# A change to a kernel

A Trainium2 kernel in raw Bass. Each change is traced through the code before it is run; then its result is given, and at the end why.

## The inputs

From the reference program:

~~~python
D_MODEL = 1024
BATCH = 1
SEQ = 512
DEPTH = 2
CHUNK = 64
SB_HEADS = 4
SB_HEAD_DIM = 64
SB_BLOCK = 128
GDN_HEADS = 4
GDN_HEAD_DIM = 128
GDN_CONV = 4
SC_WIDTH = 256
SC_CONV = 3
D_FF = 2816
PLE_DIM = 256
LN_EPS = 1e-5
NORM_EPS = 1e-6
ALPHA = (2 * DEPTH) ** 0.25
BETA = (8 * DEPTH) ** -0.25
SB_WIDTH = SB_HEADS * SB_HEAD_DIM
GDN_WIDTH = GDN_HEADS * GDN_HEAD_DIM
MIX_WIDTH = SB_WIDTH + GDN_WIDTH + SC_WIDTH
OFF_SB = 3 * SB_WIDTH
OFF_GDN_QKV = OFF_SB + 3 * GDN_WIDTH
OFF_GDN_Z = OFF_GDN_QKV + GDN_WIDTH
OFF_GDN_A = OFF_GDN_Z + GDN_HEADS
OFF_GDN_B = OFF_GDN_A + GDN_HEADS
IN_COLS = OFF_GDN_B + 3 * SC_WIDTH
HEAD_DIM = 128
N_MEM_TOK = 256
MEM_HEADS = 4
MEM_W = MEM_HEADS * HEAD_DIM
A_GROUPS = ((128, 1), (512, 4), (2048, 16))
N_A_GROUPS = len(A_GROUPS)
A_HEADS = 8
A_W = A_HEADS * HEAD_DIM
B_Q_HEADS = 8
B_KV_HEADS = 2
B_GROUP = B_Q_HEADS // B_KV_HEADS
B_W = B_Q_HEADS * HEAD_DIM
B_KV_W = B_KV_HEADS * HEAD_DIM
MIX_W = A_W
BRANCH_W = MIX_W + MEM_W
def setup_inputs(seed=0):
    out = dict(first_inputs(seed))
    for name, value in second_inputs(seed + 1).items():
        if name != "x":
            out[name + "_2"] = value
    return out
def setup_inputs(seed=0):
    import zlib
    import numpy as np
    out = dict(_drawn_inputs(seed))
    spreads = {}
    factors = {'gdn_norm_w': 8.0,
     'ple_b_gate': 8.0,
     'norm_g_2': 8.0,
     'mem_norm_g_2': 8.0,
     'mem_qn_g_2': 8.0,
     'mem_kn_g_2': 8.0,
     'qn_a_2': 8.0,
     'kn_a_2': 8.0,
     'qn_b_2': 8.0,
     'kn_b_2': 8.0}
    for name, (base, spread) in spreads.items():
        noise = np.random.default_rng([zlib.crc32(name.encode()), seed]).standard_normal(out[name].shape)
        drawn = base * np.exp(spread * noise) if base else spread * noise
        out[name] = __import__('jax').numpy.asarray(drawn.astype(out[name].dtype))
    for name, factor in factors.items():
        out[name] = (out[name] * factor).astype(out[name].dtype)
    return out
~~~

## The kernel

This version passes the check below. Parts that the changes do not touch are left out, as marked.

~~~python
from collections import namedtuple
from contextlib import ExitStack, contextmanager
import numpy as np
import concourse.bass as bass
from concourse import mybir
P = 128
S = 512
D = 1024
DC = D // P
DEPTH = 2
FF = 2816
FFC = FF // P
HEADS = 4
# ... lines 14 to 17 left out
NT = S // P
RING = 4
UNIT = 1024
MIX_TILES = 28
N_MEM = 256
# ... lines 23 to 50 left out
M_ONES, M_IDENT, M_UPPER, M_SUFFIX, M_DIAG, M_LEVEL = range(6)
LEVELS = 7
N_MAT = M_LEVEL + LEVELS
STEPS = LEVELS * NT
# ... lines 55 to 74 left out
    at, u = {}, 0
# ... lines 76 to 85 left out
BASE = unit_bases()
def build(nc, T):
    g = Chip()
    with ExitStack() as ctx:
        at = [(nc.sbuf_base + 31) // 32 * 32]
# ... lines 91 to 97 left out
        g.raw, _ = place("raw", (P, RING, UNIT), F32)
        g.wh, _ = place("w_hi", (P, RING, UNIT), F32R)
        g.wl, _ = place("w_lo", (P, RING, UNIT), F32R)
        g.Y, _ = place("Y", (P, DC, S), F32)
        g.XH, _ = place("x_hi", (P, DC, S), F32R)
        g.XL, _ = place("x_lo", (P, DC, S), F32R)
        g.T, _ = place("T", (P, 7, S), F32)
        g.vec, _ = place("vec", (P, N_VEC), F32)
        g.mat, _ = place("mat", (P, N_MAT, P), F32)
        g.small, _ = place("small", (P, 16, 16), F32)
        arena = at[0]
        g.HH, _ = place("h_hi", (P, FFC, S), F32R)
        g.HL, _ = place("h_lo", (P, FFC, S), F32R)
        assert at[0] <= nc.sbuf_usable_end, (at[0], nc.sbuf_usable_end)
        end = at[0]
        def over(name, shape, dt, kib):
            t, off = place(name, shape, dt, arena + kib * 1024)
            assert off + int(np.prod(shape[1:])) * (2 if dt == BF16 else 4) <= end, name
            return t
        g.CV = over("conv_qkv", (P, 12, S), F32, 0)
        g.PR = over("proj_rest", (P, 16, S), F32, 24)
        g.AB = over("ab", (P, S), F32, 56)
# ... lines 120 to 123 left out
        g.E = over("delta_e", (P, 4, S), F32, 40)
        g.DD = over("delta_d", (P, 4, S), F32, 48)
        g.XS = over("delta_x", (P, 2, S), F32, 56)
# ... lines 127 to 132 left out
        g.VN = over("delta_vnew", (P, S), F32, 36)
        g.TM = over("delta_tmp", (P, S), F32, 38)
# ... lines 135 to 140 stand in the diff
        g.MASK = over("masks", (P, 2304), BF16, 72)
        g.ROPE = over("rope", (P, 2, S), F32, 77)
        g.RS = over("rstd", (P, 2, S), F32, 81)
        g.MT = over("mem_tmp", (P, 4, N_MEM), F32, 81)
# ... lines 145 to 148 left out
        g.MH = over("mem_hi", (P, DC, N_MEM), F32R, 56)
        g.ML = over("mem_lo", (P, DC, N_MEM), F32R, 64)
        g.MK = over("mem_k", (P, 4, N_MEM), F32, 48)
        g.MV = over("mem_v", (P, 2, S), F32, 52)
# ... lines 153 to 157 left out
        g.ps = ctx.enter_context(nc.psum_tensor("ps", [P, 8, S], F32))
# ... lines 159 to 173 stand in the diff
        block = ctx.enter_context(nc.Block())
# ... lines 175 to 179 left out
Unit = namedtuple("Unit", "kind u t r mid")
Sum = namedtuple("Sum", "r width")
Group = namedtuple("Group", "e0 n k")
R_MEM, E_MEM, ARENA_LANDED = (0, 56), (0, 48), (5, 7)
# ... lines 184 to 187 left out
    u0, r0 = BASE["AB"][i], R_MEM[i]
# ... lines 189 to 192 left out
        mid = groups.pop(0) if t >= 2 and groups else None
# ... lines 194 to 202 left out
    for half in range(2):
# ... lines 204 to 236 left out
        mid = groups.pop(0) if t in (0, 3, 5, 7) else None
        ops += [Unit("b_q", u + 4 + t, t, R_B + 2 + t, mid), groups.pop(0), Sum(R_B + 2 + t, S)]
    for t in range(12):
        mid = groups.pop(0) if groups else None
# ... lines 241 to 264 left out
ATT_WIDTH = {"mem": N_MEM, "a": 768, "b": S}
# ... lines 266 to 283 left out
SB_OFF = (0, 512, 1024, 896)
# ... lines 285 to 287 left out
SUMS = DC - 1
HALF = S // 2
HALVES = (slice(0, HALF), slice(HALF, S))
LAST = DC - 1
# ... lines 292 to 295 left out
EARLY_AT = [sum(early(m) for m in range(n)) for n in range(9)]
# ... lines 297 to 299 left out
Y_TAIL = EARLY_AT[8]
# ... lines 301 to 304 left out
def summed(n, j, half=0):
    return SUM_AT[n] + j + 1 + (half if j in late(n) else 0)
def squared(n, j, half=0):
    return SQ_AT[n] + j + 1 + (half * len(late(n)) if j in late(n) else 0)
def stat(n, half, which):
    return 4 * n + 2 * half + which + 1
def by_half(n, half, j):
    return 16 * n + 8 * half + j + 1
def x_split(q, half, j):
# ... lines 314 to 326 stand in the diff
    s = g.s
# ... lines 328 to 346 left out
    for j in range(DC):
        sp.wait_ge(s.y_done, Y_TAIL + 8 + j + 1)
        sp.dma_start(T["out"][:, j, :], g.Y[:, j, :]).then_inc(s.out_landed, 16)
    sp.wait_ge(s.out_landed, 16 * DC)
def pool_program(nc, pool, g, T):
# ... lines 352 to 358 stand in the diff
            loops = (u1 - u) // RING if u % RING == 0 else 0
# ... lines 360 to 367 left out
    at = 0
    for m in range(DEPTH):
        low_many(at, BASE[f"mixout{m}"] + RING)
        at = BASE[f"mixout{m}"] + RING
# ... lines 372 to 378 left out
def act_program(nc, act, g, T):
    s, ps, flat = g.s, g.ps, g.flat
    link = Link(act, s.act_link)
    fn = nc.scalar.activation
    eps_ffn, eps_ln, eps_rms, one = (g.small[:, 15, k:k + 1] for k in range(4))
    def vec(name, k, n=1):
        return g.vec[:, VEC[name][0] + k:VEC[name][0] + k + n]
    def log_exp_tables():
        act.preload_act_table_set("natural_log_exp_and_others")
    def hi(u0, i=0):
        k = u0 % RING
        if u0 >= N_UNITS:
            return
        act.wait_ge(g.raw_landed[k], i * 16 + 16 * (u0 // RING + 1))
        if u0 >= RING:
            act.wait_ge(s.unit_done, i * RING + (u0 - RING + 1))
        fn(g.wh[:, k, :], g.raw[:, k, :], ACT.Copy).then_inc(s.hi_ready, 1)
# ... lines 396 to 405 left out
    def square(n, j, half=None):
        cols = slice(0, S) if half is None else HALVES[half]
# ... lines 408 to 413 left out
        fn(g.T[:, 2 + j % 2, cols], g.Y[:, j, cols], ACT.Square).then_inc(s.sq_done, 1)
    def inv_sqrt(out, src, scale, eps, sem):
# ... lines 416 to 427 stand in the diff
        units = list(units)
        def next_unit():
            if units:
                hi(units.pop(0))
# ... lines 432 to 442 left out
        deviation(n, 0, eps)
# ... lines 444 to 458 stand in the diff
                        next_unit()
# ... lines 460 to 464 left out
                    if j == 6:
                        deviation(n, 1, eps)
                    if j == 7:
                        next_unit()
# ... lines 469 to 479 stand in the diff
        with act.Fori(0, FFC // 2) as i:
            for k in range(2):
                act.wait_ge(s.unit_done, i * 4 + (u0 + 2 * k + 1))
# ... lines 483 to 509 left out
    def mixer(m):
        u0 = BASE[f"mix{m}"]
# ... lines 512 to 569 left out
        for n in range(NT):
            act.wait_ge(s.kt_done, 4 * m + n + 1)
            for h in range(HEADS):
                ins = fn(g.KD[:, n, h * P:(h + 1) * P], ps[:, 4 + n % 2, h * P:(h + 1) * P], ACT.Copy,
                         scale=g.small[:, 6, 4 * n + h:4 * n + h + 1])
# ... lines 575 to 582 left out
        for e in range(m * (STEPS - NT), (m + 1) * (STEPS - NT)):
            j = e - m * (STEPS - NT) + NT
            act.wait_ge(s.xmat_done, m * STEPS + j + 1)
# ... lines 586 to 591 stand in the diff
                o = g.CV[:, 0:4, n * P:(n + 1) * P]
# ... lines 593 to 613 left out
    def ple(l):
        n, u0 = 4 * l + 3, BASE[f"ple{l}"]
# ... lines 616 to 620 left out
        for j in range(early(n)):
            if j == 4:
                if l == 1:
                    memory_squares(0)
                hi(u0 + 9)
            act.wait_ge(s.unit_done, max(gate_unit(u0, j), u0 + 3) + 1)
            if j >= 2:
                act.wait_ge(s.y_done, y_early(n, j - 2))
# ... lines 629 to 634 stand in the diff
                log_exp_tables()
# ... lines 636 to 638 left out
        def gate(j, half):
# ... lines 640 to 645 left out
            link(fn(out, ps[:, LATE_BANK[3][j, half], 0:HALF], ACT.Exp, scale=-1.0,
                    bias=g.small[:, 12, 8 * l + j:8 * l + j + 1]))
# ... lines 648 to 651 left out
    def qk_square(r, src, width=S):
        act.wait_ge(s.qraw_done, r + 1)
        if r >= 2:
            act.wait_ge(s.qss_mm, r - 1)
        fn(g.T[:, r % 2, 0:width], src, ACT.Square).then_inc(s.qsq_done, 1)
    def qk_rstd(r, width=S):
# ... lines 658 to 662 left out
    def group(op):
# ... lines 664 to 671 left out
        if k < n:
            e = e0 + k
            kind, _, _ = att_kind(e)
            width = ATT_WIDTH[kind]
# ... lines 676 to 687 left out
    def memory_split(i):
        act.wait_ge(s.mem_stat, i + 1)
        inv_sqrt(g.MT[:, 3, :], ps[:, (3, 0)[i], 0:N_MEM], 1.0 / D, eps_rms, s.mem_std)
        for j in range(DC):
            act.wait_ge(s.mem_rms, 8 * i + j + 1)
            fn(g.MH[:, j, :], g.MT[:, 1 + j % 2, :], ACT.Copy).then_inc(s.memhi_done, 1)
# ... lines 694 to 716 stand in the diff
        if t < 12:
            act.wait_ge(s.gate_done, 12 * i + t + 1)
            fn(g.G[:, t, :], g.G[:, t, :], ACT.Silu).then_inc(s.silu_g_done, 1)
# ... lines 720 to 748 left out
    def tail(i):
        u0 = BASE["AB"][i] + (U_A, U_B)[i] - 12
# ... lines 751 to 756 left out
        if i == 0:
            act.wait_ge(s.olo_done, 12)
            act.dma_start(g.MEM[:, :, :], T["mem_t"]).then_inc(s.arena_landed, 16)
            act.dma_start(g.ROPE[:, :, :], T["rope_b"]).then_inc(s.arena_landed, 16)
        for v in range(4, 12):
# ... lines 762 to 770 stand in the diff
    for j in range(DC):
        fn(g.XH[:, j, :], g.Y[:, j, :], ACT.Copy).then_inc(s.xhi_done, 1)
# ... lines 773 to 784 left out
def dve_program(nc, dve, g, T):
    s, ps, flat = g.s, g.ps, g.flat
    link = Link(dve, s.dve_link)
    v = nc.vector
    ones, ident, upper = g.mat[:, M_ONES, :], g.mat[:, M_IDENT, :], g.mat[:, M_UPPER, :]
    def vec(name, k, n=1):
        return g.vec[:, VEC[name][0] + k:VEC[name][0] + k + n]
# ... lines 792 to 799 left out
    def add_up(acc, sq, j, sem, count):
        if j == 0:
            v.tensor_copy(acc, sq).then_inc(sem, 1)
        else:
            v.tensor_tensor(acc, acc, sq, ALU.add).then_inc(sem, 1)
        dve.wait_ge(sem, count)
    def sum_y(n, j, half=None):
        cols = slice(0, S) if half is None else HALVES[half]
# ... lines 808 to 811 left out
        add_up(g.T[:, 0, cols], g.Y[:, j, cols], j, s.ysum_done, summed(n, j, half or 0))
    def sum_sq(n, j, half=None):
# ... lines 814 to 829 stand in the diff
            for j in late(n)[:-1]:
                sum_y(n, j, half)
            if half == 0:
# ... lines 833 to 874 stand in the diff
            for k in range(2):
                j = bass.ds(i * 2 + k, 1)
                dve.wait_ge(s.silu_done, i * 2 + (FFC * c + k + 1))
                dve.wait_ge(s.unit_done, i * 4 + (u0 + 2 * k + 2))
# ... lines 879 to 886 left out
        def write(j, half=None):
# ... lines 888 to 911 left out
    def mixer(m):
        u0 = BASE[f"mix{m}"]
# ... lines 914 to 1034 left out
        for j in range(STEPS):
# ... lines 1036 to 1041 left out
            if j < NT:
                dve.wait_ge(s.xmat_done, m * STEPS + j + 1)
                v.tensor_tensor(heads(g.E[:, k, :]), over_heads(ident), heads(ps[:, k, :]), ALU.subtract)\
                    .then_inc(s.e_done, 1)
            else:
# ... lines 1047 to 1054 stand in the diff
                cols = slice((n - 1) * P, n * P)
                o = g.CV[:, 0:4, cols]
# ... lines 1057 to 1092 left out
        def write(j, half=None):
# ... lines 1094 to 1104 left out
        def write_late(j, half):
# ... lines 1106 to 1111 left out
    def ple(l):
        n = 4 * l + 3
        for k in range(2):
            dve.wait_ge(s.ph_done, 2 * l + k + 1)
# ... lines 1116 to 1122 stand in the diff
        for j in range(early(n)):
            if j >= 4:
# ... lines 1125 to 1136 left out
                memory_sums(0)
            if l == 1 and j == 4:
# ... lines 1139 to 1150 stand in the diff
            v.tensor_tensor(lo[:, j, cols], temp[j % 2], hi[:, j, cols], ALU.subtract).then_inc(sem_lo, 1)
        for j in range(DC):
            if j >= 2:
                dve.wait_ge(sem_lo, lo0 + j - 1)
            v.scalar_tensor_tensor(out=temp[j % 2], in0=src[:, j, cols], scalar=vec(gain[0], gain[1] + j), in1=rstd,
                                   op0=ALU.mult, op1=ALU.mult).then_inc(sem, 1)
            if j >= 1:
                rest(j - 1)
        rest(DC - 1)
# ... lines 1160 to 1167 left out
    def qk_raw(r, u, out, bank, width=S):
        dve.wait_ge(s.unit_done, u + 1)
        v.tensor_copy(out, ps[:, bank, 0:width]).then_inc(s.qraw_done, 1)
    def qk_apply(r, x, gain, width=S, rope=None):
        dve.wait_ge(s.qrs_done, r + 1)
        ins = v.scalar_tensor_tensor(out=x, in0=x, scalar=gain, in1=g.RS[:, r % 2, 0:width], op0=ALU.mult,
                                     op1=ALU.mult)
# ... lines 1175 to 1189 left out
        kind, hd, c = att_kind(e)
# ... lines 1191 to 1193 left out
    def group(op):
        e0, n, k = op
        e = e0 + k
        if k < n:
            kind, _, c = att_kind(e)
            width = ATT_WIDTH[kind]
# ... lines 1200 to 1208 left out
        if k >= 2:
            kind, _, _ = att_kind(e - 2)
            dve.wait_ge(s.o_mm2, e - 1)
            v.tensor_copy(out_of(e - 2), ps[:, 5, 256:384] if kind == "a" else ps[:, 7, 0:P]).then_inc(s.o_done, 1)
        if k < n:
# ... lines 1214 to 1234 stand in the diff
            i = r // 56
            qk_apply(r, x, vec("mem_k" if width == N_MEM else "mem_q", i), width)
        elif r < R_MEM[1]:
# ... lines 1238 to 1283 left out
    def tail(i):
        u0 = BASE["AB"][i] + (U_A, U_B)[i] - 12
        for t in range(0 if i else EARLY, 13):
            finish(i, t)
        for half in range(2):
# ... lines 1289 to 1294 stand in the diff
    v.memset(g.small[:, 15, 0:1], 4 * LN_EPS).then_inc(s.gated_done, 1)
    v.memset(g.small[:, 15, 1:2], LN_EPS).then_inc(s.consts_done, 1)
    v.memset(g.small[:, 15, 2:3], EPS).then_inc(s.consts_done, 1)
# ... lines 1298 to 1304 stand in the diff
    for l in range(DEPTH):
# ... lines 1306 to 1313 left out
def pe_program(nc, pe, g, T):
    s, ps, flat = g.s, g.ps, g.flat
    mm = nc.tensor.matmul
    ones, ident = g.mat[:, M_ONES, :], g.mat[:, M_IDENT, :]
    def weight(u):
        return g.wh[:, u % RING, :], g.wl[:, u % RING, :]
    def tile(u0, i, out, xh, xl, mid=()):
        wh, wl = weight(u0)
        pe.wait_ge(s.lo_ready, i * RING + (u0 + 1))
        for kc in range(DC):
            if kc == DC // 2:
                for op in mid:
                    item(op)
            c = slice(kc * P, (kc + 1) * P)
            mm(out, wh[:, c], xh[:, kc, :], start=kc == 0, stop=False)
            mm(out, wh[:, c], xl[:, kc, :], start=False, stop=False)
            ins = mm(out, wl[:, c], xh[:, kc, :], start=False, stop=kc == DC - 1)
        ins.then_inc(s.unit_done, 1)
# ... lines 1332 to 1372 left out
    def out_phase(v0, chunks, hi, lo, ready, halves=2):
        per = chunks // 2
        for half in range(halves):
# ... lines 1376 to 1406 left out
        wh, wl = weight(u)
        cols = HALVES[half]
# ... lines 1409 to 1416 left out
    def out_tiles(u0, n):
# ... lines 1418 to 1435 left out
        for q in range(3 * FFC, 4 * FFC):
            ins = block(q, ps[:, LATE_BANK[0][7, 1], 0:HALF], HALVES[1])
            if q % DC == DC - 1:
                ins.then_inc(s.unit_done, 1)
            if q == 9 * DC - 1:
# ... lines 1441 to 1467 stand in the diff
        mm(ps[:, bank, 0:N_MEM], ones, g.MT[:, 0, :], start=True, stop=False)
        mm(ps[:, bank, 0:N_MEM], ones, g.MT[:, 1 + SUMS % 2, :], start=False, stop=True).then_inc(s.mem_stat, 1)
    def ffn(c, n):
        u0, v0 = BASE[f"in{c}"], BASE[f"out{c}"]
        done = 3 if c else 1
        banks = (0, 2, 1, 3)
# ... lines 1474 to 1486 left out
    def mixer(m):
        u0 = BASE[f"mix{m}"]
# ... lines 1489 to 1585 left out
        def join_x(j):
# ... lines 1587 to 1590 left out
            for h in range(HEADS):
# ... lines 1592 to 1594 left out
                else:
                    ins = nc.tensor.transpose(ps[:, k, c], g.C[:, j % 2, c], ident)
            ins.then_inc(s.xmat_done, 1)
        def join_y(j):
# ... lines 1599 to 1616 stand in the diff
        def out_chunk(t, kc, first=False, last=False):
            wh, wl = weight(v0 + t)
            c, out = slice(kc * P, (kc + 1) * P), ps[:, OUT_BANK[t], :]
# ... lines 1620 to 1682 left out
    def ple(l):
        n, u0 = 4 * l + 3, BASE[f"ple{l}"]
# ... lines 1685 to 1705 left out
        if l == 1:
            pe.wait_ge(s.mem_std, 1)
        for j in late(n):
            half_tile(ps[:, LATE_BANK[3][j, 0], 0:HALF], gate_unit(u0, j), 0, s.late_mm)
        pe.wait_ge(s.y_done, y_early(n, 5))
# ... lines 1711 to 1717 stand in the diff
            if kk == kks // 2:
                for op in mid:
                    item(op)
            kc = v * kks + kk
            w = slice(kk * width, (kk + 1) * width)
            first, last = kc == 0, kc == DC - 1
# ... lines 1724 to 1730 stand in the diff
        ins.then_inc(s.unit_done, 1)
    flat_t = g.T[:, :, :].rearrange("p a b -> p (a b)")
    tokens = [slice(c, S, 4) for c in range(NT)]
    natural = [slice(c * P, (c + 1) * P) for c in range(NT)]
    def scores(e):
        kind, hd, c = att_kind(e)
# ... lines 1737 to 1745 left out
        kind, hd, c = att_kind(e)
# ... lines 1747 to 1752 left out
    def group(op):
# ... lines 1754 to 1782 left out
        if k < n:
            e = e0 + k
            kind, hd, _ = att_kind(e)
            pe.wait_ge(s.qk_done, R_A + 6 * (hd + 1) if kind == "a" else
                       R_B + 3 + hd if kind == "b" else R_MEM[e // 48] + 5 + hd)
            if kind == "a":
                pe.wait_ge(s.p_done, E_A)
                pe.wait_ge(s.smax_done, e)
            elif e >= 2:
                pe.wait_ge(s.p_done, e - 1)
            for q, key, at, width in scores(e):
# ... lines 1794 to 1825 stand in the diff
        else:
            r, width = op
# ... lines 1828 to 1830 left out
            mm(ps[:, 2, 0:width], ones, g.T[:, r % 2, 0:width], start=True, stop=True).then_inc(s.qss_mm, 1)
    def attend(i):
# ... lines 1833 to 1838 stand in the diff
            elif op.kind == "a_v":
                grp, half = op.t % 12 // 4, op.t // 12
# ... lines 1841 to 1853 stand in the diff
                    pe.wait_ge(s.gate_done, 12 * i + op.t - 1)
                tile(op.u, 0, ps[:, op.t % 2, :], g.XH, g.XL, op.mid)
# ... lines 1856 to 1864 left out
    def tail(i):
        u0 = BASE["AB"][i] + (U_A, U_B)[i] - 12
        pe.wait_ge(s.o_done, N_TILES_ATT[i])
# ... lines 1868 to 1874 stand in the diff
        ffn(2 * l, 4 * l)
# ... lines 1876 to 1894 left out
        for half in range(2):
# ... lines 1896 to 1911 left out
        proj = x["ple_w_proj"][l].reshape(2, P, 2, 4, P).transpose(2, 1, 3, 0, 4).reshape(2, P, UNIT)
# ... lines 1913 to 1921 left out
    for half in range(2):
        for grp in range(3):
# ... lines 1924 to 1999 left out
    T = {k: nc.dram_tensor("in_" + k, a.shape, mybir.dt.from_np(a.dtype), kind="ExternalInput").ap()
         for k, a in arrays.items()}
# ... lines 2002 to 2005 left out
~~~

## The check

Each version is built for the chip and then run in the instruction-level simulator with its race detector on. The run must end, and the outputs must be finite and agree with the reference within bounds. A version can fail by a data race, a semaphore race, a deadlock, NaN or inf, wrong values, a read of memory that it has not written, or a refusal by the build. The simulator fills memory that was never written with NaN and refuses most reads of bytes that still belong to an earlier tile.

## Change 1, to the kernel above

~~~diff
--- before.py
+++ after.py
@@ -135,6 +135,7 @@
         g.PT_ = over("ple_p", (P, 2, S), F32, 0)
         g.PH = over("ple_hi", (P, 2, S), F32R, 4)
         g.PL = over("ple_lo", (P, 2, S), F32R, 8)
+        g.PP = over("ple_proj", (P, 2, S), F32, 12)
         g.VV = over("v_tok", (P, 3, 4, S), F32, 0)
         g.QR = over("qk", (P, 2, 6, S), F32, 24)
         g.O = over("o", (P, 12, S), F32, 48)
@@ -159,15 +160,15 @@
         g.flat = g.ps[:, :, :].rearrange("p b n -> p (b n)")
         names = """x_landed const_landed arena_landed hi_ready lo_ready unit_done consts_done
             silu_done gated_done hhi_done hlo_done y_done ylate_done late_mm ysum_done sq_done sqsum_done stat_done
-            var_done std_done norm_done x_done xhi_done xlo_done mean_sq rsq_done rsum_done rstat_done mem_sq mem_sum mem_stat mem_std mem_rms dve_link act_link out_landed
+            var_done std_done centre_done norm_done x_done xhi_done xlo_done mean_sq rsq_done rsum_done xsum_done mem_sq mem_sum mem_stat mem_std mem_rms dve_link act_link out_landed
             ph_done pl_done sig_done proj_evac cvs_done z_done
             sbvt_done sbv_copied z_mm zs_done ln_done sp_done suf_done arg_done att_done sbo_done
             mixsrc_done mixhi_done mixlo_done qksq_done ss_done ssr_done qkn_done
             ab_t gates_in gates_out g_done gcol_mm gcol_done ug_done gb_mm eg_done kd_in kd_out egc_done
-            dec_in dec_out kk_mm m_done kt_done kd_done vt_done vb_done c_done xmat_done xcopy_done ymat_done
+            dec_in dec_out kk_mm m_done kt_done kd_done vt_done vb_done c_done xmat_done xcopy_done ymat_done turn_done dcopy_done
             e_done qdec_done ks_done r_done vn_mm vn_done o_mm o_copied ds_mm s_done osq_done oss_mm osr_done
             memhi_done memlo_done qraw_done qsq_done qss_mm qrs_done qk_done vcopy_done
-            s_mm smax_done p_done pn_done pt_mm ptc_done o_mm2 o_done gate_done silu_g_done gout_done ohi_done olo_done
+            s_mm smax_done p_done pn_done pt_mm ptc_done o_mm2 o_done gate_done silu_g_done gout_done ohi_done olo_done proj_copied
             rms_done""".split()
         g.s = namedtuple("Semaphores", names)(*(ctx.enter_context(nc.semaphore(n)) for n in names))
         g.raw_landed = [ctx.enter_context(nc.semaphore(f"raw_landed{i}")) for i in range(RING)]
@@ -314,13 +315,32 @@
     return j + 1 if q == 0 else 8 + 16 * (q - 1) + 8 * half + j + 1
 LATE_BANK = {0: {(7, 0): 7, (7, 1): 3}, 1: {(6, 0): 7, (7, 0): 4, (6, 1): 3, (7, 1): 5},
              3: {(6, 0): 2, (7, 0): 3, (6, 1): 4, (7, 1): 5}}
-STAT_BANK = {0: ((4, 5), (6, 7)), 1: ((6, 1), (7, 4)), 3: ((3, 2), (6, 7))}
+STAT_BANK = {0: (4, 7), 1: (6, 3), 3: (6, 4)}
+SLOT_BANK = {0: (5, 6), 1: (4, 7), 3: (7, 3)}
 def norm_kind(n):
     return n % 4 if n % 2 else 0
+def norm_bank(g, n, half):
+    b = STAT_BANK[norm_kind(n)][half]
+    return g.ps[:, b, 0:HALF], g.ps[:, b, HALF:S]
+def norm_slot(g, n, j):
+    return g.ps[:, SLOT_BANK[norm_kind(n)][j % 2], 0:HALF]
 X_SPLIT = 8 + 16 * 7
 X_PARTS = (HALVES, (slice(0, S),))
-MEM_BANK = ((0, 4), (0, 6))
-X_BANK = ((3, 6), (4,))
+X_EARLY = (0, 4)
+SQUARE_SLOTS = ((2, 3, 4, 0, 1), (2, 3, 4))
+VALUE_BANK = ((1, 5), (6, 7))
+def rms_bank(g, i, part):
+    if i == 0:
+        return g.ps[:, 2, HALVES[part]], norm_bank(g, 7, part)[1], (norm_slot(g, 7, 0), norm_slot(g, 7, 1))
+    return g.ps[:, 2, :], g.ps[:, 3, :], (g.ps[:, 4, :], g.ps[:, 5, :])
+def key_out(g, i, t):
+    return g.ps[:, 0, t * N_MEM:(t + 1) * N_MEM] if i == 0 else g.ps[:, t, 0:N_MEM]
+def rms_square(g, i, part, j):
+    return g.T[:, SQUARE_SLOTS[i][j % len(SQUARE_SLOTS[i])], X_PARTS[i][part]]
+def rsq(i, part, j):
+    return 16 * i + 8 * part + j + 1
+def rsum(i, part, j):
+    return 16 * i + 8 * part + j + 1 if i == 0 else 16 + j - 2
 def gate_unit(u0, j):
     return u0 + j + (0, 0, 0, 1, 2, 2, 2, 2)[j]
 def sync_program(nc, sp, g, T):
@@ -352,7 +372,9 @@
     s = g.s
     def low(k, ready):
         pool.wait_ge(s.hi_ready, ready)
-        pool.tensor_tensor(g.wl[:, k, :], g.raw[:, k, :], g.wh[:, k, :], ALU.subtract).then_inc(s.lo_ready, 1)
+        for part in (slice(0, UNIT // 2), slice(UNIT // 2, UNIT)):
+            ins = pool.tensor_tensor(g.wl[:, k, part], g.raw[:, k, part], g.wh[:, k, part], ALU.subtract)
+        ins.then_inc(s.lo_ready, 1)
     def low_many(u0, u1):
         u = u0
         while u < u1:
@@ -416,12 +438,22 @@
         link(fn(out, src, ACT.Ln, scale=scale, bias=eps))
         fn(out, out, ACT.Exp, scale=-0.5).then_inc(sem, 1)
     def mean_square(n, half):
-        act.wait_ge(s.stat_done, stat(n, half, 0))
-        fn(g.T[:, 0, HALVES[half]], ps[:, STAT_BANK[norm_kind(n)][half][0], 0:HALF], ACT.Square, scale=1.0 / D)\
-            .then_inc(s.mean_sq, 1)
+        act.wait_ge(s.stat_done, stat(n, half, 1))
+        total, _ = norm_bank(g, n, half)
+        fn(g.T[:, 0, HALVES[half]], total, ACT.Square, scale=1.0 / D).then_inc(s.mean_sq, 1)
     def deviation(n, half, eps):
         act.wait_ge(s.var_done, 2 * n + half + 1)
-        inv_sqrt(g.T[:, 5, HALVES[half]], g.T[:, 6, HALVES[half]], 1.0, eps, s.std_done)
+        _, rstd = norm_bank(g, n, half)
+        log = g.T[:, 5, HALVES[half]]
+        link(fn(log, g.T[:, 6, HALVES[half]], ACT.Ln, bias=eps))
+        act.wait_ge(s.centre_done, by_half(n, half, 1))
+        fn(rstd, log, ACT.Exp, scale=-0.5).then_inc(s.std_done, 1)
+    def x_rstd(i, part):
+        total, rstd, _ = rms_bank(g, i, part)
+        log = g.T[:, 5, X_PARTS[i][part]]
+        act.wait_ge(s.rsum_done, rsum(i, part, DC - 1))
+        link(fn(log, total, ACT.Ln, scale=1.0 / D, bias=eps_rms))
+        fn(rstd, log, ACT.Exp, scale=-0.5).then_inc(s.std_done, 1)
     def norm(n, eps, units, gates=None, middle=None):
         if n == 0:
             act.wait_ge(s.const_landed, 32)
@@ -444,15 +476,19 @@
         for half in range(2):
             cols = HALVES[half]
             for j in range(DC):
+                z, shift = norm_slot(g, n, j), vec("ln_b", 8 * n + j)
                 act.wait_ge(s.norm_done, by_half(n, half, j))
-                fn(g.Y[:, j, cols], g.Y[:, j, cols], ACT.Identity, scale=vec("ln_g", 8 * n + j),
-                   bias=vec("ln_b", 8 * n + j)).then_inc(s.x_done, 1)
-                act.wait_ge(s.x_done, by_half(n, half, j))
-                if n < 7:
-                    fn(g.XH[:, j, cols], g.Y[:, j, cols], ACT.Copy).then_inc(s.xhi_done, 1)
+                if n == 7:
+                    if j >= 5:
+                        act.wait_ge(s.rsum_done, rsum(0, half, j - 5))
+                    fn(rms_square(g, 0, half, j), z, ACT.Square, bias=shift).then_inc(s.rsq_done, 1)
                 else:
-                    x_square(0, half, j)
-                    if half and j in (2, 5):
+                    fn(g.XH[:, j, cols], z, ACT.Identity, bias=shift).then_inc(s.xhi_done, 1)
+                fn(g.Y[:, j, cols], z, ACT.Identity, bias=shift).then_inc(s.x_done, 1)
+                if n == 7 and half:
+                    if j == 2:
+                        x_rstd(0, 0)
+                    if j in (2, 5):
                         next_unit()
                 if half == 0:
                     if j == 1:
@@ -469,11 +505,13 @@
                         if middle is not None:
                             middle()
         assert not units
-    def x_square(i, part, j):
-        if j >= 2:
-            act.wait_ge(s.rsum_done, SUMS * (2 * i + part) + j - 1)
-        cols = X_PARTS[i][part]
-        fn(g.T[:, 2 + j % 2, cols], g.Y[:, j, cols], ACT.Square).then_inc(s.rsq_done, 1)
+    def x_square(j):
+        act.wait_ge(s.y_done, Y_TAIL + j + 1)
+        if 3 <= j < X_EARLY[1] + 3:
+            act.wait_ge(s.xsum_done, j - 2)
+        elif j >= 3:
+            act.wait_ge(s.rsum_done, rsum(1, 0, j - 3))
+        fn(rms_square(g, 1, 0, j), g.Y[:, j, :], ACT.Square).then_inc(s.rsq_done, 1)
     def ffn(c, n):
         u0, v0 = BASE[f"in{c}"], BASE[f"out{c}"]
         act.preload_act_table(ACT.Silu)
@@ -586,6 +624,9 @@
             if e >= 2:
                 act.wait_ge(s.ymat_done, e - 1)
             fn(g.XS[:, j % 2, :], ps[:, j % NT, :], ACT.Copy).then_inc(s.xcopy_done, 1)
+            if NT <= j - 2 < STEPS - NT:
+                act.wait_ge(s.turn_done, m * (STEPS - 2 * NT) + j - 2 - NT + 1)
+                fn(g.DD[:, (j - 2) % NT, :], ps[:, 5 + 2 * (j % 2), :], ACT.Copy).then_inc(s.dcopy_done, 1)
         log_exp_tables()
         for n in range(NT + 2):
             if n < NT:
@@ -629,6 +670,9 @@
             fn(g.T[:, 4 + j % 2, :], ps[:, j % 4, :], ACT.Sigmoid, bias=vec("ple_b", 8 * l + j))\
                 .then_inc(s.sig_done, 1)
             hi(u0 + 5 + j + j // 4)
+            if j == 4:
+                for t in range(2):
+                    fn(g.PP[:, t, :], ps[:, 6 + t, :], ACT.Copy).then_inc(s.proj_copied, 1)
             if j >= 1:
                 square(n, j - 1)
             if l == 1 and j == 4:
@@ -694,23 +738,24 @@
     def memory(i):
         u0 = BASE["AB"][i]
         if i == 1:
-            for j in range(DC):
-                act.wait_ge(s.y_done, Y_TAIL + j + 1)
-                x_square(1, 0, j)
+            for j in range(X_EARLY[1], DC):
+                x_square(j)
             for v in range(4):
                 hi(u0 + v + 4)
         for part, cols in enumerate(X_PARTS[i]):
-            act.wait_ge(s.rstat_done, 2 * i + part + 1)
-            inv_sqrt(g.T[:, 5, cols], ps[:, X_BANK[i][part], 0:cols.stop - cols.start], 1.0 / D, eps_rms, s.std_done)
-            if part == 0:
-                if i == 0:
-                    hi(u0 + 8)
+            _, _, slots = rms_bank(g, i, part)
+            if i or part:
+                x_rstd(i, part)
+            if i == 1:
                 for t in range(2):
                     qk_square(R_MEM[i] + t, g.MK[:, t, :], N_MEM)
             for j in range(DC):
-                at = DC * (2 * i + part) + j + 1
-                act.wait_ge(s.rms_done, at)
-                fn(g.XH[:, j, cols], g.T[:, 2 + j % 2, cols], ACT.Copy).then_inc(s.xhi_done, 1)
+                act.wait_ge(s.rms_done, rsq(i, part, j))
+                fn(g.XH[:, j, cols], slots[j % 2], ACT.Copy).then_inc(s.xhi_done, 1)
+            if i == 0 and part == 0:
+                hi(u0 + 8)
+                for t in range(2):
+                    qk_square(R_MEM[i] + t, g.MK[:, t, :], N_MEM)
         for t in range(5 if i == 0 else 4, 6):
             hi(u0 + t + 4)
     def finish(i, t):
@@ -762,9 +807,11 @@
             if i == 0 and v == 6:
                 act.wait_ge(s.arena_landed, 16 * ARENA_LANDED[1])
                 memory_squares(1)
-            if i == 0 and v == 8:
+            if i == 0 and v == 7:
                 log_exp_tables()
                 memory_split(1)
+                for j in range(X_EARLY[1]):
+                    x_square(j)
             hi(u0 + v + 4)
     hi(0)
     act.wait_ge(s.x_landed, 16)
@@ -814,16 +861,10 @@
         cols = slice(0, S) if half is None else HALVES[half]
         dve.wait_ge(s.sq_done, squared(n, j, half or 0))
         add_up(g.T[:, 1, cols], g.T[:, 2 + j % 2, cols], j, s.sqsum_done, summed(n, j, half or 0))
-    def low(q, j, half=None):
-        cols = slice(0, S) if half is None else HALVES[half]
-        dve.wait_ge(s.xhi_done, x_split(q, half or 0, j))
-        v.tensor_tensor(g.XL[:, j, cols], g.Y[:, j, cols], g.XH[:, j, cols], ALU.subtract).then_inc(s.xlo_done, 1)
-    def x_sum(i, part, j):
-        if j < SUMS:
-            cols = X_PARTS[i][part]
-            dve.wait_ge(s.rsq_done, DC * (2 * i + part) + j + 1)
-            add_up(g.T[:, 1, cols], g.T[:, 2 + j % 2, cols], j, s.rsum_done, SUMS * (2 * i + part) + j + 1)
-    def norm(n, write):
+    def x_sum(j):
+        dve.wait_ge(s.rsq_done, rsq(1, 0, j))
+        add_up(g.T[:, 1, :], rms_square(g, 1, 0, j), j, s.xsum_done, j + 1)
+    def norm(n, write, middle=None):
         def late_part(half):
             for j in late(n):
                 write(j, half)
@@ -833,42 +874,53 @@
                 sum_sq(n, early(n) - 1)
             for j in late(n)[:-1]:
                 sum_sq(n, j, half)
-        def banks(half):
-            return (ps[:, b, 0:HALF] for b in STAT_BANK[norm_kind(n)][half])
         def variance(half):
-            total, squares = banks(half)
+            _, squares = norm_bank(g, n, half)
             var = g.T[:, 6, HALVES[half]]
-            dve.wait_ge(s.stat_done, stat(n, half, 1))
             dve.wait_ge(s.mean_sq, 2 * n + half + 1)
             link(v.scalar_tensor_tensor(out=var, in0=squares, scalar=1.0 / D, in1=g.T[:, 0, HALVES[half]],
                                         op0=ALU.mult, op1=ALU.subtract))
             v.tensor_scalar(var, var, 0.0, None, ALU.max).then_inc(s.var_done, 1)
+            for j in range(2):
+                centre(half, j)
         def centre(half, j):
             if j < DC:
-                total, _ = banks(half)
+                total, _ = norm_bank(g, n, half)
                 y = g.Y[:, j, HALVES[half]]
-                link(v.scalar_tensor_tensor(out=y, in0=total, scalar=-1.0 / D, in1=y, op0=ALU.mult, op1=ALU.add))
-        def after(half, j):
+                v.scalar_tensor_tensor(out=y, in0=total, scalar=-1.0 / D, in1=y, op0=ALU.mult, op1=ALU.add)\
+                    .then_inc(s.centre_done, 1)
+        def scaled(half, j):
+            _, rstd = norm_bank(g, n, half)
+            dve.wait_ge(s.centre_done, by_half(n, half, j))
+            if half or j >= 2:
+                dve.wait_ge(s.x_done, by_half(n, half, j - 2))
+                if n < 7:
+                    dve.wait_ge(s.xlo_done, x_split(n + 1, half, j - 2))
+            v.scalar_tensor_tensor(out=norm_slot(g, n, j), in0=g.Y[:, j, HALVES[half]], scalar=vec("ln_g", 8 * n + j),
+                                   in1=rstd, op0=ALU.mult, op1=ALU.mult).then_inc(s.norm_done, 1)
+        def low(half, j):
             if n < 7:
-                low(n + 1, j, half)
-            else:
-                x_sum(0, half, j)
+                cols = HALVES[half]
+                dve.wait_ge(s.xhi_done, x_split(n + 1, half, j))
+                dve.wait_ge(s.x_done, by_half(n, half, j))
+                v.scalar_tensor_tensor(out=g.XL[:, j, cols], in0=norm_slot(g, n, j), scalar=vec("ln_b", 8 * n + j),
+                                       in1=g.XH[:, j, cols], op0=ALU.add, op1=ALU.subtract).then_inc(s.xlo_done, 1)
         late_part(0)
         variance(0)
         for half in range(2):
-            cols = HALVES[half]
-            centre(half, 0)
             dve.wait_ge(s.std_done, 2 * n + half + 1)
             for j in range(DC):
-                v.tensor_tensor(g.Y[:, j, cols], g.Y[:, j, cols], g.T[:, 5, cols], ALU.mult).then_inc(s.norm_done, 1)
+                scaled(half, j)
                 if j >= 1:
-                    after(half, j - 1)
-                centre(half, j + 1)
+                    low(half, j - 1)
+                centre(half, j + 2)
                 if half == 0 and j == 3:
                     late_part(1)
                 if half == 0 and j == 6:
                     variance(1)
-            after(half, DC - 1)
+                if half and j == 3 and middle is not None:
+                    middle()
+            low(half, DC - 1)
     def ffn(c, n):
         u0, v0 = BASE[f"in{c}"], BASE[f"out{c}"]
         with dve.Fori(0, FFC // 2) as i:
@@ -1047,8 +1099,6 @@
                 bank = 4 + 2 * (k % 2)
                 dve.wait_ge(s.e_done, m * STEPS + j - NT + 1)
                 dve.wait_ge(s.ymat_done, m * (STEPS - NT) + j - NT + 1)
-                if j < STEPS - NT:
-                    link(v.tensor_tensor(g.DD[:, k, :], g.DD[:, k, :], ps[:, bank + 1, :], ALU.subtract))
                 v.tensor_tensor(g.E[:, k, :], g.E[:, k, :], ps[:, bank, :], ALU.subtract).then_inc(s.e_done, 1)
         def gated(n):
             if 1 <= n <= NT:
@@ -1116,7 +1166,7 @@
             v.tensor_tensor(g.PL[:, k, :], g.PT_[:, k, :], g.PH[:, k, :], ALU.subtract).then_inc(s.pl_done, 1)
         def write(j, half=None):
             cols = slice(0, S) if half is None else HALVES[half]
-            proj = ps[:, 4 + j % 4, cols]
+            proj = ps[:, 4 + j % 4, cols] if half is None else g.PP[:, j - 6, cols]
             link(v.tensor_tensor(g.T[:, 6, cols], g.T[:, 4 + j % 2, cols], proj, ALU.mult))
             v.scalar_tensor_tensor(out=g.Y[:, j, cols], in0=g.Y[:, j, cols], scalar=ALPHA, in1=g.T[:, 6, cols],
                                    op0=ALU.mult, op1=ALU.add).then_inc(s.y_done if half is None else s.ylate_done, 1)
@@ -1139,12 +1189,13 @@
                 memory_norm(0)
         def write_late(j, half):
             dve.wait_ge(s.sig_done, 10 * l + 2 * half + j + 1)
+            dve.wait_ge(s.proj_copied, 2 * l + j - 5)
             if j == 6 and half == 0:
                 dve.wait_ge(s.y_done, y_early(n, 5))
             else:
                 dve.wait_ge(s.ylate_done, y_late(n, half, j) - 1)
             write(j, half)
-        norm(n, write_late)
+        norm(n, write_late, (lambda: memory_raw(0)) if l == 1 else None)
     def rms(src, gain, hi, lo, temp, rstd, cols, sem, k0, sem_hi, hi0, sem_lo, lo0):
         def rest(j):
             dve.wait_ge(sem_hi, hi0 + j + 1)
@@ -1214,21 +1265,40 @@
             dve.wait_ge(s.p_done, e + 1)
             link(v.reciprocal(den, den))
             v.tensor_scalar(buf, buf, den, None, ALU.mult).then_inc(s.pn_done, 1)
+    def memory_raw(i):
+        dve.wait_ge(s.unit_done, BASE["AB"][i] + 2)
+        for t in range(2):
+            v.tensor_copy(g.MK[:, t, :], key_out(g, i, t)).then_inc(s.qraw_done, 1)
+    def x_norm(i, part):
+        cols = X_PARTS[i][part]
+        _, rstd, slots = rms_bank(g, i, part)
+        def low(j):
+            dve.wait_ge(s.xhi_done, X_SPLIT + rsq(i, part, j))
+            v.tensor_tensor(g.XL[:, j, cols], slots[j % 2], g.XH[:, j, cols], ALU.subtract).then_inc(s.xlo_done, 1)
+        dve.wait_ge(s.std_done, 16 + 2 * i + part + 1)
+        if i == 0:
+            dve.wait_ge(s.x_done, by_half(7, 1, DC - 1))
+        for j in range(DC):
+            if j >= 2 or part:
+                dve.wait_ge(s.xlo_done, X_SPLIT + rsq(i, part, j - 2))
+            v.scalar_tensor_tensor(out=slots[j % 2], in0=g.Y[:, j, cols], scalar=vec("norm_g", 8 * i + j), in1=rstd,
+                                   op0=ALU.mult, op1=ALU.mult).then_inc(s.rms_done, 1)
+            if j >= 1:
+                low(j - 1)
+        low(DC - 1)
+    def memory_values(i):
+        dve.wait_ge(s.unit_done, BASE["AB"][i] + 6)
+        for t in range(2):
+            v.tensor_copy(g.MV[:, t, :], ps[:, VALUE_BANK[i][t], :]).then_inc(s.vcopy_done, 1)
     def memory(i):
-        u0, (kb, vb) = BASE["AB"][i], MEM_BANK[i]
-        if i == 1:
-            for j in range(DC):
-                x_sum(1, 0, j)
-        for t in range(2):
-            qk_raw(R_MEM[i] + t, u0 + t, g.MK[:, t, :], kb + t, N_MEM)
-        for part, cols in enumerate(X_PARTS[i]):
-            at = DC * (2 * i + part)
-            dve.wait_ge(s.std_done, 16 + 2 * i + part + 1)
-            rms(g.Y, ("norm_g", 8 * i), g.XH, g.XL, [g.T[:, 2, cols], g.T[:, 3, cols]], g.T[:, 5, cols], cols,
-                s.rms_done, at, s.xhi_done, X_SPLIT + at, s.xlo_done, X_SPLIT + at)
-        dve.wait_ge(s.unit_done, u0 + 6)
-        for t in range(2):
-            v.tensor_copy(g.MV[:, t, :], ps[:, vb + t, :]).then_inc(s.vcopy_done, 1)
+        if i == 0:
+            x_norm(0, 0)
+            memory_values(0)
+            x_norm(0, 1)
+        else:
+            memory_raw(1)
+            x_norm(1, 0)
+            memory_values(1)
     def norm_tile(r, width):
         x = normed(g, r)
         if r % 56 < 8:
@@ -1289,6 +1359,8 @@
             if i == 0 and half:
                 memory_sums(1)
                 memory_norm(1)
+                for j in range(X_EARLY[1]):
+                    x_sum(j)
             dve.wait_ge(s.unit_done, u0 + 6 * half + 6)
             for j in range(4 * half, 4 * half + 4):
                 v.tensor_tensor(g.Y[:, j, :], g.Y[:, j, :], ps[:, j, :], ALU.add).then_inc(s.y_done, 1)
@@ -1298,7 +1370,8 @@
     v.memset(g.small[:, 15, 3:4], 1.0).then_inc(s.consts_done, 1)
     dve.wait_ge(s.x_landed, 16)
     for j in range(DC):
-        low(0, j)
+        dve.wait_ge(s.xhi_done, j + 1)
+        v.tensor_tensor(g.XL[:, j, :], g.Y[:, j, :], g.XH[:, j, :], ALU.subtract).then_inc(s.xlo_done, 1)
     dve.wait_ge(s.const_landed, 32)
     v.tensor_scalar(g.small[:, 12, :], g.vec[:, VEC["ple_b"][0]:VEC["ple_b"][0] + 16], -1.0, None, ALU.mult)\
         .then_inc(s.consts_done, 1)
@@ -1441,27 +1514,29 @@
                 stats(n, 0)
     def stats(n, half):
         cols = HALVES[half]
-        total, squares = (ps[:, b, 0:HALF] for b in STAT_BANK[norm_kind(n)][half])
+        total, squares = norm_bank(g, n, half)
         if n == 0:
             pe.wait_ge(s.const_landed, 32)
         pe.wait_ge(s.ysum_done, summed(n, 6, half))
         mm(total, ones, g.T[:, 0, cols], start=True, stop=False)
         pe.wait_ge(s.sqsum_done, summed(n, 6, half))
-        mm(squares, ones, g.T[:, 1, cols], start=True, stop=False)
+        mm(squares, ones, g.T[:, 1, cols], start=False, stop=False, skip_group_check=True)
         pe.wait_ge(s.ylate_done, y_late(n, half, LAST))
         mm(total, ones, g.Y[:, LAST, cols], start=False, stop=True).then_inc(s.stat_done, 1)
         pe.wait_ge(s.sq_done, squared(n, LAST, half))
-        mm(squares, ones, g.T[:, 2 + LAST % 2, cols], start=False, stop=True).then_inc(s.stat_done, 1)
+        mm(squares, ones, g.T[:, 2 + LAST % 2, cols], start=False, stop=True, skip_group_check=True)\
+            .then_inc(s.stat_done, 1)
     def keep_clock(count, bank):
         for _ in range(count):
             mm(ps[:, bank, :], ones, g.mat[:, 0:4, :].rearrange("p a n -> p (a n)"), start=True, stop=True)
-    def rms_stats(i, part=0):
-        cols, at = X_PARTS[i][part], 2 * i + part
-        out = ps[:, X_BANK[i][part], 0:cols.stop - cols.start]
-        pe.wait_ge(s.rsum_done, SUMS * (at + 1))
-        mm(out, ones, g.T[:, 1, cols], start=True, stop=False)
-        pe.wait_ge(s.rsq_done, DC * (at + 1))
-        mm(out, ones, g.T[:, 2 + LAST % 2, cols], start=False, stop=True).then_inc(s.rstat_done, 1)
+    def rms_stats(i, part, first, end):
+        out, _, _ = rms_bank(g, i, part)
+        if X_EARLY[i] and first == X_EARLY[i]:
+            pe.wait_ge(s.xsum_done, X_EARLY[i])
+            mm(out, ones, g.T[:, 1, :], start=True, stop=False).then_inc(s.rsum_done, 1)
+        for j in range(first, end):
+            pe.wait_ge(s.rsq_done, rsq(i, part, j))
+            mm(out, ones, rms_square(g, i, part, j), start=j == 0, stop=j == DC - 1).then_inc(s.rsum_done, 1)
     def memory_stats(i, bank):
         pe.wait_ge(s.mem_sum, SUMS * (i + 1))
         pe.wait_ge(s.mem_sq, 8 * i + 8)
@@ -1599,18 +1674,28 @@
             k = j % NT
             pe.wait_ge(s.xcopy_done, m * (STEPS - NT) + j - NT + 1)
             pe.wait_ge(s.e_done, m * STEPS + j - 1)
+            if j >= 2 * NT:
+                pe.wait_ge(s.dcopy_done, m * (STEPS - 2 * NT) + j - 2 * NT + 1)
             for h in range(HEADS):
                 c = slice(h * P, (h + 1) * P)
                 ins = mm(ps[:, 4 + 2 * (k % 2), c], g.DD[:, k, c], g.XS[:, k % 2, c], start=True, stop=True)
-            for h in range(HEADS if j < STEPS - NT else 0):
+            ins.then_inc(s.ymat_done, 1)
+        def join_turn(j):
+            k, at = j % NT, m * (STEPS - 2 * NT) + j - NT
+            pe.wait_ge(s.e_done, m * STEPS + j + 1)
+            if j >= NT + 2:
+                pe.wait_ge(s.dcopy_done, at - 1)
+            for h in range(HEADS):
                 c = slice(h * P, (h + 1) * P)
-                ins = mm(ps[:, 5 + 2 * (k % 2), c], g.XS[:, k % 2, c], g.DD[:, k, c], start=True, stop=True)
-            ins.then_inc(s.ymat_done, 1)
+                ins = nc.tensor.transpose(ps[:, 5 + 2 * (k % 2), c], g.E[:, k, c], ident)
+            ins.then_inc(s.turn_done, 1)
         for j in range(STEPS + 1):
             if j < STEPS:
                 join_x(j)
             if j > NT:
                 join_y(j - 1)
+            if NT <= j - 2 < STEPS - NT:
+                join_turn(j - 2)
         v0 = BASE[f"mixout{m}"]
         pe.wait_ge(s.lo_ready, v0 + 3)
         pe.wait_ge(s.mixlo_done, 8 * m + 4)
@@ -1711,7 +1796,7 @@
         half_tile(ps[:, LATE_BANK[3][6, 1], 0:HALF], gate_unit(u0, 6), 1, s.unit_done)
         stats(n, 0)
         half_tile(ps[:, LATE_BANK[3][7, 1], 0:HALF], gate_unit(u0, 7), 1, s.unit_done)
-    def value_unit(u, v, kks, width, hi, lo, cols, bank, mid=(), freed=None):
+    def value_unit(u, v, kks, width, hi, lo, cols, banks, mid=(), freed=None):
         wh, wl = weight(u)
         pe.wait_ge(s.lo_ready, u + 1)
         for kk in range(kks):
@@ -1724,7 +1809,7 @@
             for t, c in enumerate(cols):
                 if first and freed is not None:
                     pe.wait_ge(s.vcopy_done, freed + t + 1)
-                out = ps[:, bank + t, 0:width]
+                out = ps[:, banks[t], 0:width]
                 mm(out, hi[:, kc, c], wh[:, w], start=first, stop=False)
                 mm(out, hi[:, kc, c], wl[:, w], start=False, stop=False)
                 ins = mm(out, lo[:, kc, c], wh[:, w], start=False, stop=last)
@@ -1794,32 +1879,36 @@
                 ins = mm(flat[:, 4 * S + at:4 * S + at + width], q, key, start=True, stop=True)
             ins.then_inc(s.s_mm, 1)
     def memory(i):
-        u0, (kb, vb) = BASE["AB"][i], MEM_BANK[i]
+        u0 = BASE["AB"][i]
         def key(t):
-            tile(u0 + t, 0, ps[:, kb + t, 0:N_MEM], g.MH, g.ML)
+            tile(u0 + t, 0, key_out(g, i, t), g.MH, g.ML)
         def value(t):
-            value_unit(u0 + 2 + t, t, 2, S, g.MH, g.ML, natural[0:2], vb)
+            value_unit(u0 + 2 + t, t, 2, S, g.MH, g.ML, natural[0:2], VALUE_BANK[i])
         pe.wait_ge(s.memlo_done, 8 * i + 8)
         if i == 0:
             key(0)
             stats(7, 1)
+            rms_stats(0, 0, 0, 4)
             key(1)
-            for t in range(2):
-                value(t)
-            rms_stats(0, 0)
+            rms_stats(0, 0, 4, DC)
+            value(0)
+            pe.wait_ge(s.std_done, 17)
+            rms_stats(0, 1, 0, 4)
+            value(1)
+            rms_stats(0, 1, 4, DC)
             for t in range(2, 4):
                 value(t)
-            rms_stats(0, 1)
+            pe.wait_ge(s.qraw_done, 2)
+            pe.wait_ge(s.std_done, 18)
+            pe.wait_ge(s.xlo_done, X_SPLIT + 8)
         else:
             pe.wait_ge(s.y_done, Y_TAIL + 4)
             for t in range(2):
                 key(t)
-            pe.wait_ge(s.y_done, Y_TAIL + 8)
-            for t in range(2):
+            rms_stats(1, 0, X_EARLY[1], DC)
+            for t in range(4):
                 value(t)
-            rms_stats(1)
-            for t in range(2, 4):
-                value(t)
+            pe.wait_ge(s.std_done, 19)
     def item(op):
         if isinstance(op, Group):
             group(op)
@@ -1833,6 +1922,7 @@
         for op in PLANS[i]:
             if isinstance(op, Unit) and op.kind == "mem_q" and op.t == 0:
                 pe.wait_ge(s.xlo_done, X_SPLIT + 8 * (i + 2))
+            if isinstance(op, Unit) and op.kind in ("mem_k", "mem_q") and op.t == (3, 0)[i]:
                 pe.wait_ge(s.vcopy_done, V_MEM[i] + 2)
             if not isinstance(op, Unit):
                 item(op)
@@ -1841,13 +1931,13 @@
                 if op.t % 12 == 0:
                     pe.wait_ge(s.qraw_done, R_A + 24 * half)
                     pe.wait_ge(s.qrs_done, R_A + 24 * half)
-                value_unit(op.u, op.t % 4, 2, S, g.XH, g.XL, tokens if grp else natural, 0, op.mid,
+                value_unit(op.u, op.t % 4, 2, S, g.XH, g.XL, tokens if grp else natural, range(4), op.mid,
                            V_A + 12 * half + 4 * (grp - 1) if grp else None)
             elif op.kind == "b_v":
                 if op.t == 0:
                     pe.wait_ge(s.qraw_done, R_B + 2)
                     pe.wait_ge(s.qrs_done, R_B + 2)
-                value_unit(op.u, op.t, 4, 256, g.XH, g.XL, natural, 0, op.mid)
+                value_unit(op.u, op.t, 4, 256, g.XH, g.XL, natural, range(4), op.mid)
             elif op.kind == "gate":
                 pe.wait_ge(s.qraw_done, (R_MEM[1], R_B + 10)[i])
                 if op.t >= 2:
@@ -1868,7 +1958,7 @@
         pe.wait_ge(s.gate_done, 12 * i + 12)
         def ready(k, half, _):
             pe.wait_ge(s.olo_done, 12 * i + 2 * k + 2)
-            if i == 0 and half and k == 4:
+            if i == 0 and half and k == 2:
                 memory_stats(1, 0)
         out_phase(u0, 12, g.OH, g.OL, ready)
     for l in range(DEPTH):
~~~

### Trace

1. Hunks in order.
- `g.PP`: 4 KiB at arena +12.
- Semaphores: `rstat_done` gives way to `xsum_done`; `centre_done`, `turn_done`, `dcopy_done`, `proj_copied` are added.
- Bank tables: `STAT_BANK` holds one bank per half, and `SLOT_BANK`, `rms_bank`, `key_out`, `VALUE_BANK`, `rsq`, `rsum` are new.
- Pool `low`: two half-width subtracts, increment on the second.
- Act: rstd goes to PSUM, `norm` reads slots, `x_square` is re-indexed, `DD` is copied from banks 5/7, `PP` from 6/7, and `memory` and `tail` are reordered.
- DVE: `centre`, `scaled`, `low`, `x_norm`, `memory_raw`, `memory_values`; the `DD` subtraction is removed.
- PE: `stats` in one bank, `rms_stats` per chunk, `join_turn`, value banks as a list, memory waits moved.

2. Pool. Does one increment cover both subtracts? Each Q7 core takes its own partitions of instruction N before those of N+1, and completion needs all cores, so the second completion covers the first. The halves are disjoint and neither reads the other.

3. `stats` in one bank. `mm(total, ..., start=True)` clears the written-bits of the whole bank. `mm(squares, ..., start=False, skip_group_check=True)` then finds clear bits in columns 256:512 and overwrites; the final matmuls add. The Trainium skill's PSUM page describes exactly this idiom for disjoint columns with `first_mm` only once. No other start falls between them in `stats`. Closed.

4. Is each statistics bank free? Kind 0, half 1 uses bank 7, which held late tile (7,0); `stats(n,0)` already waited for `ylate_done` of that tile. Kind 1, half 1 uses bank 3, late tile (6,1); the `ysum_done` of j=6 follows its write. Kind 3 uses 6 and 4: bank 4 is (6,1), covered likewise. Bank 6 held projection 6, now copied by Act; `write_late` waits `proj_copied >= 2*l + 1` before the sum that `stats` awaits.

5. `PP`. Is projection 6/7 present at Act j=4? The wait is `gate_unit(u0,4)+1 = u0+7`, past the second projection unit u0+5. DVE takes j=6,7 from `PP` only, after `proj_copied` 1 and 2 (3 and 4 for l=1). The region starts where `PL` ends. Its earlier `HH` reads precede these units on PE, and it is written before it is read.

6. Norm handshakes, n=0. `variance(0)` issues centres 0 and 1, so `centre_done` is 2; Act waits `by_half(0,0,1)=2` before writing rstd to the bank that DVE was reading. The loop issues centres 2..7, giving 8. `variance(1)` at j=6 gives 10, and Act waits 10. DVE touches that bank next only after `std_done`. Slots: half 0, j=2 waits `x_done` 1 and `xlo_done` x_split(1,0,0)=9; half 1, j=0 waits `x_done` 7 and `xlo_done` 15, the slot's previous user j=6. Act and DVE otherwise hold different slot banks, since `low` waits `x_done`. Each DVE operation has one PSUM tensor input.

7. Norm 7 and `rms_square(0,...)`. Slots T 2,3,4,0,1: j=5 waits `rsum(0,0,0)=1`, then reuses T2; half 1 uses other columns. Cyclic wait? PE runs `stats(7,1)`, then sums 0..3, key 1, sums 4..7, value 0, then waits `std_done` 17. Act gives 17 at half 1, j=2 after `rsum` 8, before its `next_unit()`. PE's sums for half 1 need squares already issued by then, so `value(1)` precedes anything needing its unit. `memory_raw(0)` on DVE waits key 1, which depends only on half-0 squares. No cycle.

8. Memory 0 banks. rstd for part 0 replaces bank 6, columns 256:512, after norm half 0 finished. Total is bank 2; PE writes its other half only after `std_done` 17, so Act's read has ended. Part 1 rstd in bank 4 follows `rsum` 16, hence all norm readers. Values use 1 and 5, keys share bank 0; key 1's start clears bits of a finished group. `x_norm` part 1, j=0 waits X_SPLIT+7, the j=6 user.

9. Does moving the `vcopy_done` wait to t=3 for i=0 expose bank 1? `mem_q` t=0 waits `xlo_done >= X_SPLIT+16`. DVE issues `memory_values(0)` before `x_norm(0,1)`, and its queue is strict FIFO, so the copy precedes those increments. The output banks of `mem_q` are left out, but this covers them if t=0 comes first among units.

10. Tail and memory 1. `memory_stats(1,0)` is now at half 1, k=2, before tail unit 8. It needs Act squares at v=6 and DVE sums; Act has converted unit 9 by then and needs only unit 6 or 7 done. `memory_split(1)` at v=7 gets its statistic while PE still has units 8 to 10 ready. Bank 0 was drained before `memory_sums(1)`. `x_square(3)` waits `xsum_done` 1; j=6 waits 4; j=7 waits `rsum` 18, the matmul of j=4. Final `rsum` is 16+1+4=21, as `x_rstd` expects. The removed `Y_TAIL + 8` wait is replaced by `x_square(7)`, which waits it, feeding `rms_stats` before `value` writes banks 6 and 7.

11. Mixer. E is reduced by DDᵀ·XS, and DD was reduced by its transpose, so DD = Eᵀ if they start so; the initial DD line is left out. STEPS=28, turns j=4..23, 20 per m. `join_turn(4)` waits `e_done` 5 and writes bank 5. Act's j=6 iteration waits turn 1 and copies bank 5 to DD[0]; `join_y(8)` waits `dcopy` 1. `join_turn(6)` also waits `dcopy` 1 before reusing bank 5. Last: turn 23 is copied at Act j=25, and `join_y(27)` waits 20. PE issues join_x(j), join_y(j-1), join_turn(j-2), all needing Act iterations before j. DVE reads 4/6 while Act reads 5/7.

12. Weighing. Every traced count agrees and no cycle appears. The riskiest access is Act writing rstd into a bank that DVE reads; `act.wait_ge(s.centre_done, by_half(n, half, 1))` closes it. What remains is which banks the left-out projection tiles and `keep_clock` calls use during half 1. The printed lines forecast a pass.

Verdict before the run: it passes the check (chance of passing: 73 in 100).

### Result

The version passed the check. It also gave the right result on a Trainium2 chip.

## Why change 1 passed

A near version failed with a data race:

~~~text
PsumBankConflict: PSUM bank conflict (core 0): DVE READ(ps) and the earlier PE WRITE(ps) both use PSUM bank 2, partitions 0-31, and nothing orders them: the earlier instruction is PE instruction #10793 and engine DVE is only synchronized with PE instructions through #10780.
Prior Instruction I-18475 :  PE Matmult wait:S[qsq_done]>=1 out=[dt.float32@ps_set+1024:[[4096, 128], [1, 256]]] in=[dt.float32@T_55_set:[[3584, 128], [1, 256]], dt.float32@mat_57_set:[[1536, 128], [1, 128]]] start_tensor_calc=True stop_tensor_calc=True tile_size=(128, 128) tile_position=(0, 0)  update:S[qss_mm]++1
[cut]
~~~

From that version to this one:

~~~diff
--- before.py
+++ after.py
@@ -329,8 +329,8 @@
 X_EARLY = (0, 4)
 SQUARE_SLOTS = ((2, 3, 4, 0, 1), (2, 3, 4))
-VALUE_BANK = ((2, 5), (6, 7))
+VALUE_BANK = ((1, 5), (6, 7))
 def rms_bank(g, i, part):
     if i == 0:
-        return g.ps[:, 1, HALVES[part]], norm_bank(g, 7, part)[1], (norm_slot(g, 7, 0), norm_slot(g, 7, 1))
+        return g.ps[:, 2, HALVES[part]], norm_bank(g, 7, part)[1], (norm_slot(g, 7, 0), norm_slot(g, 7, 1))
     return g.ps[:, 2, :], g.ps[:, 3, :], (g.ps[:, 4, :], g.ps[:, 5, :])
 def key_out(g, i, t):
@@ -1287,15 +1287,17 @@
                 low(j - 1)
         low(DC - 1)
+    def memory_values(i):
+        dve.wait_ge(s.unit_done, BASE["AB"][i] + 6)
+        for t in range(2):
+            v.tensor_copy(g.MV[:, t, :], ps[:, VALUE_BANK[i][t], :]).then_inc(s.vcopy_done, 1)
     def memory(i):
-        u0 = BASE["AB"][i]
         if i == 0:
             x_norm(0, 0)
+            memory_values(0)
             x_norm(0, 1)
         else:
             memory_raw(1)
             x_norm(1, 0)
-        dve.wait_ge(s.unit_done, u0 + 6)
-        for t in range(2):
-            v.tensor_copy(g.MV[:, t, :], ps[:, VALUE_BANK[i][t], :]).then_inc(s.vcopy_done, 1)
+            memory_values(1)
     def norm_tile(r, width):
         x = normed(g, r)
@@ -1921,4 +1923,5 @@
             if isinstance(op, Unit) and op.kind == "mem_q" and op.t == 0:
                 pe.wait_ge(s.xlo_done, X_SPLIT + 8 * (i + 2))
+            if isinstance(op, Unit) and op.kind in ("mem_k", "mem_q") and op.t == (3, 0)[i]:
                 pe.wait_ge(s.vcopy_done, V_MEM[i] + 2)
             if not isinstance(op, Unit):
~~~

The riskiest reuse is PSUM bank 2. Key sum-of-squares matmuls write it with `mm(ps[:, 2, 0:width], ones, ..., start=True, stop=True).then_inc(s.qss_mm, 1)`, ordered by `qsq_done`, not by DVE's value copy.

In the near version `VALUE_BANK[0]` was `(2, 5)`, and DVE copied the values only after `x_norm(0, 1)`. The message shows PE Matmult I-18475 writing 256 columns at `ps+1024`, which is bank 2, and waiting only `S[qsq_done]>=1`. DVE's read of bank 2, likely the `MV[:, 0, :]` copy, was synchronized with PE only through #10780, against #10793.

Here the values sit in banks 1 and 5, and bank 2 holds the RMS totals. Their last reader is Act's Ln in `x_rstd(0, 1)`. `pe.wait_ge(s.std_done, 18)`, one of the closing waits of PE's `memory(0)`, holds PE before any plan item can write bank 2. The copy now stands before `x_norm(0, 1)`, and a `vcopy_done` wait covers `mem_k` or `mem_q` at `op.t == 3`.

The deciding rule is the checker's: accesses by two engines to one bank and quadrant need an order. The PSUM page of the Trainium skill says the same for one bank and quadrant. The chip run of the passing version was right; the near version on a chip is not run.

The trace in hindsight. Steps 8 and 9 came nearest, but neither tested the `qss_mm` matmul in bank 2, which is the access that broke the near version; `std_done` 18 closes it.

Step 7, "PE's sums for half 1 need squares already issued by then": false. At `std_done` 17 Act has issued squares j=0 to 2; `rms_stats(0, 1, 0, 4)` also needs j=3, issued after `next_unit()`. The same step's "depends only on half-0 squares" is false too: PE runs `stats(7, 1)` before key 1, and that waits for half-1 sums and squares of the norm.

Step 9 considers only `mem_q`: its question names `vcopy_done` "to t=3", yet the guard admits `("mem_k", "mem_q")`. Its closure rested on left-out unit order.

The result settles step 12's doubt about projection tiles and `keep_clock` calls, as far as the checker goes. Step 11 left DD's start open; that is settled too. Other recounted values hold: 10, 15, 18, 20, 21.

To carry over. When a change moves results to another PSUM bank, list every later matmul that writes the old and new banks, small statistics matmuls included, and find the wait that orders each after the last reader.
